# A change to a kernel

A Trainium2 kernel in raw Bass. Each change is traced through the code before it is run; then its result is given, and at the end why.

## The inputs

From the reference program:

~~~python
D_MODEL = 1024
BATCH = 1
SEQ = 512
DEPTH = 1
D_CONV = D_MODEL
CONV_WIDTH = 3
N_HEADS = 16
HEAD_DIM = 64
D_ATTN = N_HEADS * HEAD_DIM
ATTN_PATTERNS = ((128, 1), (512, 4), (2048, 16))
QB = 128
IN_COLS = 4 * D_CONV + 4 * D_ATTN + 2 * D_MODEL
EPS = 1e-6
NEG_INF = -1e30
FORCE_SCORE = 1e9
ROPE_THETA = 500000.0
Q_BLOCK = 128
A_HEADS = 8
A_KV_HEADS = 2
A_HEAD_DIM = 64
A_ROPE_DIM = A_HEAD_DIM // 4
CMP_LEN = 32
CMP_STRIDE = 16
CMP_HIDDEN = 256
SLC_LEN = 64
SLC_TOPK = 16
WINDOW = 512
A_WIDTH = A_HEADS * A_HEAD_DIM
A_KV_WIDTH = A_KV_HEADS * A_HEAD_DIM
B_HEADS = 8
Q_LORA = 256
KV_LORA = 128
B_NOPE = 64
B_ROPE = 32
B_V = 64
B_QK = B_NOPE + B_ROPE
B_WIDTH = B_HEADS * B_V
MIX_WIDTH = A_WIDTH + B_WIDTH
IN_SIZES = (A_WIDTH, A_KV_WIDTH, A_KV_WIDTH, A_KV_WIDTH, A_KV_WIDTH, A_KV_WIDTH, A_KV_WIDTH,
            3 * A_HEADS, Q_LORA, KV_LORA, B_ROPE)
IN_WIDTH = sum(IN_SIZES)
P_HEADS = 8
N_KEYS = 128
N_EXPERTS = N_KEYS * N_KEYS
P_KEY_DIM = 256
P_TOPK = 16
def setup_inputs(seed=0):
    out = dict(first_inputs(seed))
    for name, value in second_inputs(seed + 1).items():
        if name != "x":
            out[name + "_2"] = value
    return out
def setup_inputs(seed=0):
    import zlib
    import numpy as np
    out = dict(_drawn_inputs(seed))
    spreads = {}
    factors = {'norm_g': 3.433,
     'b_merge': 8.0,
     'norm1_gain_2': 3.031,
     'nsa_q_gain_2': 8.0,
     'nsa_kc_gain_2': 8.0,
     'nsa_ks_gain_2': 8.0,
     'nsa_kw_gain_2': 8.0,
     'mla_q_lora_gain_2': 5.789,
     'mla_kv_lora_gain_2': 5.125,
     'mla_q_gain_2': 6.065,
     'mla_k_gain_2': 5.643,
     'out_gain_a_2': 5.417,
     'out_gain_b_2': 5.332,
     'norm2_gain_2': 8.0,
     'peer_w_q_2': 5.375,
     'peer_sub_keys_2': 5.353,
     'peer_u_2': 5.925,
     'peer_v_2': 5.339}
    for name, (base, spread) in spreads.items():
        noise = np.random.default_rng([zlib.crc32(name.encode()), seed]).standard_normal(out[name].shape)
        drawn = base * np.exp(spread * noise) if base else spread * noise
        out[name] = __import__('jax').numpy.asarray(drawn.astype(out[name].dtype))
    for name, factor in factors.items():
        out[name] = (out[name] * factor).astype(out[name].dtype)
    return out
~~~

## The kernel

This version passes the check below. Parts that the changes do not touch are left out, as marked.

~~~python
from contextlib import ExitStack
import concourse.bass as bass
import numpy as np
from concourse import mybir
F32 = mybir.dt.float32
F32R = mybir.dt.float32r
BF16 = mybir.dt.bfloat16
I32 = mybir.dt.int32
U32 = mybir.dt.uint32
ALU = mybir.AluOpType
ACT = mybir.ActivationFunctionType
AX = mybir.AxisListType.X
P = 128
T = 512
TT = T // P
D = 1024
# ... lines 17 to 50 left out
N_CMP = 31
# ... lines 52 to 63 left out
def _consts():
    parts, at = [], 0
# ... lines 66 to 74 left out
    put("ident", np.eye(P))
# ... lines 76 to 115 left out
GAIN = dict(norm_g=0, final_g=8, b_merge=16, conv_w=32, norm1=56, q=64, kc=65, ks=66, kw=67,
            cq=68, ckv=70, mq=71, mk=72, out=73, norm2=81, pos=89, nope=121, width=122, half_width=123)
# ... lines 118 to 128 left out
def two_layer_kernel(nc, tiles, x_t, consts, gains, alibi, positions, cmp_w1, cmp_w2, w_uq, w_ukv,
                     sub_keys, peer_u, peer_v, gates_dram, acts_dram, out, out_rows):
    ctx = ExitStack()
    with ctx:
        def sem(name):
            return ctx.enter_context(nc.semaphore(name))
        KB = 1024
        base = nc.sbuf_base if isinstance(nc.sbuf_base, int) else 0
        base = (base + 255) // 256 * 256
        def at(name, place, shape, dt=F32):
            return nc.alloc_sbuf_tensor_at(name, shape, dt, offset=base + int(place))
# ... lines 140 to 160 left out
        rstd = cols("rstd", 64)
# ... lines 162 to 186 left out
        R = (place + 63) // 64 * 64
# ... lines 188 to 208 left out
        diag = at("diag", R + 86 * KB, [P, 2, P])
        pick = at("pick", R + 87 * KB, [P, 160])
        head_y = [at(f"head_y{n}", R + a * KB, [P, T]) for n, a in enumerate((40, 42))]
        head_m = [at(f"head_m{n}", R + a * KB, [P, T]) for n, a in enumerate((60, 86))]
# ... lines 213 to 219 left out
        krg = at("krg", R + 38 * KB, [P, T])
# ... lines 221 to 225 left out
        sqk = at("sqk", R + 68 * KB, [P, 2, T])
        sqc = at("sqc", R + 72 * KB, [P, 3, T])
        rope = at("rope", R + 78 * KB, [P, 4, T])
        pos_i = at("pos_i", R + 97.75 * KB, [P, T], I32)
        pos_f = at("pos_f", R + 99.75 * KB, [P, T])
        turns = at("turns", R + 94 * KB, [P, T])
        angle = at("angle", R + 90 * KB, [P, 2, T])
        angle_abs = at("angle_abs", R + 48 * KB, [P, 2, T])
        kp = at("kp", R + 90 * KB, [P, 2, CMP_LEN // 2, 2 * N_CMP])
        hid = at("hid", R + 72 * KB, [P, 4, 2 * N_CMP])
        hid_rows = at("hid_rows", R + 74 * KB, [P, 2, 256])
        vtb = at("vtb", R + 97.75 * KB, [P, 2, TT, P])
        rtmp = at("rtmp", R + 68 * KB, [P, 2, T])
        wuq = at("wuq", R, [P, 2, 8, P])
        wukv = at("wukv", R + 90 * KB, [P, 2, 8, 64])
        mv = at("mv", R + 10 * KB, [P, TT, T])
        sqb = at("sqb", R + 18 * KB, [P, 5, T])
        mq = at("mq", 64 * KB, [P, 8, T])
        mk = at("mk", 80 * KB, [P, 8, T])
        pair_prob = [[at(f"pair_prob{n}_{e}", R + a * KB, [P, QALL]) for e, a in enumerate(places)]
                     for n, places in enumerate([(18, 23), (28, 60), (65, 70), (0, 5)])]
        cprobT = at("cprobT", R + 76 * KB, [P, T])
        cmp_prob = cprob[:, :].rearrange("p (t e n) -> p t e n", t=TT, e=2)
        cmp_real = cmp_prob[:, :, :, 0:N_CMP]
        o_a = at("o_a", R + 33 * KB, [P, 4, T])
        o_b = at("o_b", R + 90 * KB, [P, 4, T])
        sqo = at("sqo", R + 78 * KB, [P, 4, T])
        pq = at("pq", R + 32 * KB, [P, TT, 16, P])
        sqf = at("sqf", R + 64 * KB, [P, 16, T])
        subk = at("subk", R + 16 * KB, [P, 16, P])
        ssb = at("ssb", R, [P, 16, P])
        srep = at("srep", R + 8 * KB, [P, 16, P])
        cand = at("cand", R + 24 * KB, [P, 8, 16, 16])
# ... lines 259 to 282 left out
        bank = [ctx.enter_context(nc.psum_tensor(f"bank{i}", [P, T], F32)) for i in range(8)]
        def k(name, rows=slice(0, P), cols=None):
            a, b = CONST[name]
            return con[rows, a:b] if cols is None else con[rows, a + cols.start:a + cols.stop]
        def g(name, j=0, rows=slice(0, P)):
            a = GAIN[name] + j
            return gain[rows, a:a + 1]
        ident, ones = k("ident"), k("ones")
# ... lines 291 to 299 left out
        diag_made, row_made, normed, hi_act, lo_act = (sem(s) for s in ("diag_made", "row_made", "normed", "hi_act", "lo_act"))
# ... lines 301 to 313 left out
        def S(name):
            if name not in named:
                named[name] = sem(name)
            return named[name]
# ... lines 318 to 325 left out
        def multiply(pe, j, hi, lo, before=None, chunks=range(KC), first=0):
# ... lines 327 to 329 left out
            for kc in chunks:
                w = slice(kc * P, (kc + 1) * P)
# ... lines 332 to 334 left out
                to, x, xl = bank[j.slot][:, 0:T - first], hi[:, kc, first:T], lo[:, kc, first:T]
                pe.matmul(to, wh, x, start=(kc == 0), stop=False)
                pe.matmul(to, wh, xl, start=False, stop=False)
                last = pe.matmul(to, wl, x, start=False, stop=(kc == KC - 1))
            if chunks[-1] == KC - 1:
                last.then_inc(job_done, 1)
        def result_of(eng, j):
            eng.wait_ge(job_done, j.n + 1 + RING)
        def was_taken(eng, j):
            eng.wait_ge(taken[j.slot], j.turn + 2)
        def turn(pe, out, x, unit):
            return pe.transpose(out, x, unit)
        def window(kind, r, rows=slice(0, P)):
            a = {"halves": 32, "one": 95, "two": 130}[kind] - r
# ... lines 349 to 356 stand in the diff
        half = [slice(0, 64), slice(64, P)]
        PAIRS = []
        for c in range(4):
            for b in range(2):
                PAIRS.append(dict(
                    q=[qh[half[e], c, :] for e in range(2)], k=[ksw[half[e], b, :] for e in range(2)],
                    v=[[vtb[:, b, kb, half[e]] for kb in range(TT)] for e in range(2)],
                    rq=(rq_a, 2 * c), gate=3 * c + 1 + b, first=(b == 0), last=False, cmp=c if b else None,
                    chunk=c, closes=(b == 1)))
        for j in range(4):
            PAIRS.append(dict(
                q=[mq[0:96, 2 * j + e, :] for e in range(2)], k=[mk[0:96, 2 * j + e, :] for e in range(2)],
                v=[[mv[:, kb, 64 * (2 * j + e):64 * (2 * j + e) + 64] for kb in range(TT)] for e in range(2)],
                rq=(rq_b, 2 * j), gate=None, first=True, last=True, cmp=None, chunk=4 + j, closes=True))
# ... lines 371 to 374 left out
        def pair_scores(pe, i, step):
            x = PAIRS[i]
            before = 3 * i + step - 2
            if i >= 8 and step == 0:
                pe.wait_ge(S("roped"), 15)
# ... lines 380 to 395 left out
        def pair_turn(pe, i, e):
            pe.wait_ge(S("p_scaled"), 8 * i + 4 * e + 4)
            for step in range(3):
# ... lines 399 to 401 left out
                for qt, col in PAIR_STEPS[step]:
                    for kb in range(qt + 1):
                        last = turn(pe, bank[4 + t % 2][:, col + kb * P:col + (kb + 1) * P],
                                    pair_prob[i % 4][e][:, QOFF[qt] + kb * P:QOFF[qt] + (kb + 1) * P], ident)
                last.then_inc(S("p_turned"), 1)
        def cmp_turn(pe, c):
# ... lines 408 to 411 left out
            for qt in range(TT):
                last = turn(pe, bank[7][0:64, qt * P:(qt + 1) * P], cprob[:, 64 * qt:64 * qt + 64], ident)
            last.then_inc(S("c_turned"), 1)
        def pair_mix(pe, i):
# ... lines 416 to 426 left out
            if x["cmp"] is not None:
                pe.wait_ge(S("c_copied"), x["cmp"] + 1)
                for e in range(2):
                    rows = slice(32 * e, 32 * e + N_CMP)
# ... lines 431 to 434 left out
        def turn_selection(pe, tt):
            pe.wait_ge(S("vals_step"), 3 * tt + 3)
            if tt:
                pe.wait_ge(S("sel_copied"), sel_copies(tt - 1))
                for n in range(3):
                    last = turn(pe, bank[4][:, n * P:(n + 1) * P], sel[:, n, :, :].rearrange("p h k -> p (h k)"), ident)
            else:
                last = turn(pe, bank[4][:, 0:P], idxf[:, :], ident)
# ... lines 443 to 479 left out
        def _(pool):
# ... lines 481 to 490 left out
            def power(n_ms, n):
                pool.wait_ge(ms_made, n_ms)
                pool.tensor_tensor(rstd[:, 0:n], ms[:, 0:n], neg_half[:, 0:n], ALU.pow).then_inc(rstd_made, 1)
# ... lines 494 to 505 left out
            pool.dma_start(pos_i[:, :], positions.broadcast_to((P, T))).then_inc(S("pos_w2_landed"), 16)
# ... lines 507 to 511 left out
            for n, (rows_, cols_) in enumerate([(slice(0, 64), slice(32, 33)), (slice(64, P), slice(33, 34)),
                                                (slice(0, P), slice(95, 96)), (slice(0, P), slice(130, 132))]):
# ... lines 514 to 582 left out
        def _(pe):
# ... lines 584 to 593 left out
            def scores(step):
                for qt, col in PAIR_STEPS[step]:
                    for e in range(2):
                        rows = slice(64 * e, 64 * e + 64)
                        pe.matmul(bank[FIRST_BANK[step][e]][:, col:col + QW[qt]], qT[rows, qt * P:(qt + 1) * P],
                                  kT[rows, 0:QW[qt]], start=True, stop=True).then_inc(scores_made, 1)
            def turn_probs(e):
                for step in range(3):
                    for qt, col in PAIR_STEPS[step]:
                        for kb in range(qt + 1):
                            last = turn(pe, bank[4 + step][:, col + kb * P:col + (kb + 1) * P],
                                                prob[:, e, QOFF[qt] + kb * P:QOFF[qt] + (kb + 1) * P], ident)
                    last.then_inc(probs_turned, 1)
            def mix_values():
                for qt in range(TT):
                    for kb in range(qt + 1):
                        at_ = QOFF[qt] + kb * P
                        for e in range(2):
                            rows = slice(64 * e, 64 * e + 64)
# ... lines 613 to 619 left out
            def two_heads(c, first=False):
# ... lines 621 to 639 left out
                for tt in range(TT):
                    last = turn(pe, bank[7][:, tt * P:(tt + 1) * P], vT[:, tt * P:(tt + 1) * P], ident)
# ... lines 642 to 679 left out
            for b in range(2):
                was_taken(pe, Job(J_D + 8 + b))
                for tt in range(TT):
                    last = turn(pe, bank[4 + b][:, tt * P:(tt + 1) * P], vsw[:, b, tt * P:(tt + 1) * P], ident)
                last.then_inc(S("vb_turned"), 1)
            pe.wait_ge(S("d_finished"), 4)
            for tt in range(TT):
                last = turn(pe, bank[6][:, tt * 24:(tt + 1) * 24], krg[0:24, tt * P:(tt + 1) * P],
                                    k("ident", slice(0, 24), slice(0, 24)))
            last.then_inc(S("gates_turned"), 1)
            halves = k("halves")
            def quarter(b, j, w, squares, first=False, last=False):
                return pe.matmul(bank[b][32 * j:32 * j + 32, :], w, squares, start=first, stop=last)
            pe.wait_ge(setup_done, 7)
            pe.wait_ge(S("d_finished"), 13)
            for j, (w, squares) in enumerate([(window("halves", 2), sqk[:, 0, :]), (window("halves", 2), sqk[:, 1, :]),
                                              (window("one", 2), sqc[:, 0, :]), (window("one", 2), sqc[:, 2, :])]):
                quarter(7, j, w, squares, first=True)
            quarter(7, 2, window("one", 2), sqc[:, 1, :])
            for j in range(4):
                last = quarter(7, j, window("halves", 0), sqq[:, j, :], last=True)
# ... lines 701 to 709 left out
            def rows_of(b, y, r, n, width):
                for e in range(n):
                    last = pe.matmul(bank[b][e * width:(e + 1) * width, :], ident[:, r + e:r + e + 1].broadcast_to((P, width)),
                                     y[:, :], start=True, stop=True)
                last.then_inc(row_made, 1)
            def turn_heads(b, y):
                for tt in range(TT):
                    last = turn(pe, bank[b][:, tt * P:(tt + 1) * P], y[:, tt * P:(tt + 1) * P], ident)
# ... lines 718 to 722 left out
            all_ = slice(0, P)
# ... lines 724 to 732 left out
            for kv in range(2):
                pe.wait_ge(S("hid_made"), kv + 1)
                for half in range(2):
                    last = turn(pe, bank[kv][:, 256 + 64 * half:256 + 64 * half + 2 * N_CMP],
                                        hid_rows[hid_at[kv], kv, half * P:(half + 1) * P],
                                        k("ident", hid_at[kv], hid_at[kv]))
# ... lines 739 to 741 left out
            for grp in range(2):
                for part in range(2):
                    pe.matmul(bank[3][64 * grp:64 * grp + 64, 0:N_CMP], w2s[:, 0, part, :],
                              hid[:, part, grp * N_CMP:(grp + 1) * N_CMP], start=(part == 0), stop=(part == 1))
            for grp in range(2):
                for part in range(2):
                    last = pe.matmul(bank[3][32 * grp:32 * grp + N_CMP, 64 + 64 * grp:128 + 64 * grp],
                                     hid[:, 2 + part, grp * N_CMP:(grp + 1) * N_CMP], w2s[:, 1, part, :],
                                     start=(part == 0), stop=(part == 1))
            last.then_inc(S("kc_step"), 1)
            pe.wait_ge(S("latents"), 2)
            rows_of(6, head_y[0], 2, 2, 64)
            pe.wait_ge(S("latents"), 3)
            rows_of(7, head_y[0], 34, 2, 64)
            def kc_squares():
                pe.wait_ge(S("kc_step"), 5)
                pe.matmul(bank[3][0:N_CMP, 384:386], kc_sq[:, :], halves, start=True, stop=True).then_inc(ssq_made, 1)
            def kc_rows():
                pe.wait_ge(diag_made, 2)
                for grp in range(2):
                    last = pe.matmul(bank[3][64 * grp:64 * grp + 64, 256:256 + N_CMP], ones[0:N_CMP, 0:64],
                                     diag[0:N_CMP, grp, 0:N_CMP], start=True, stop=True)
                last.then_inc(row_made, 1)
            def kc_rotate():
# ... lines 766 to 778 stand in the diff
                        last = pe.matmul(b[:, :], wuq[:, c, p, :], cqr[:, c, :], start=(c == 0), stop=(c == 1))
                elif p < 12:
                    j = p - 8
                    last = pe.matmul(b[:, :], wukv[:, 0, 2 * j:2 * j + 2, :].rearrange("p h d -> p (h d)"), ckvr[:, :],
                                     start=True, stop=True)
                else:
                    tt = p - 12
                    last = pe.matmul(b[:, :], ckvr[:, tt * P:(tt + 1) * P],
# ... lines 787 to 793 stand in the diff
                    else:
                        quarter(6, j, window("halves", 2), sqb[:, j, :])
                if part == 2:
                    pe.wait_ge(S("kr_step"), 1)
                    for j in range(4):
                        last = quarter(6, j, window("two", 2, slice(64, 96)), sqb[64:96, 4, :], last=True)
                last.then_inc(S("mla_sums_made"), 1)
            product(0)
            rotate(2, all_, k("rot64"), qh[:, 2, :])
            kc_squares()
            product(1)
            rotate(3, all_, k("rot64"), qh[:, 3, :])
            product(2)
            pe.wait_ge(S("kw_normed"), 2)
# ... lines 808 to 829 stand in the diff
            pe.wait_ge(S("head_step"), 10)
            turn_heads(7, head_y[1])
            for i in range(len(PAIRS)):
                if i + 2 < len(PAIRS):
                    pair_scores(pe, i + 2, 0)
                    pair_scores(pe, i + 2, 1)
                if i < 8:
                    if i == 0:
                        pe.wait_ge(S("rq_made"), 2)
                    else:
                        pe.wait_ge(S("mk_normed"), i)
                    if i >= 2:
                        pe.wait_ge(S("c_copied"), i // 2)
                    rows_of(7, head_y[1], K_ROW(i), 1, 96)
# ... lines 844 to 871 left out
            for m, chunk in enumerate((0, 6, 7)):
# ... lines 873 to 880 left out
            for kc in range(KC):
                to = bank[4 + kc // 4][:, (kc % 4) * P:(kc % 4 + 1) * P]
                pe.matmul(to, act_hi[:, kc, 0:P].bitcast(F32), ident, start=(kc % 4 == 0), stop=False)
                last = pe.matmul(to, act_lo[:, kc, 0:P].bitcast(F32), ident, start=False, stop=(kc % 4 == 3))
# ... lines 885 to 931 left out
            mine = slice(DT, T)
            def add_residual(dc):
                return pe.matmul(bank[dc][:, mine], res[:, dc, 0:P], ident, start=False, stop=False)
            def v_job(grp, dc):
# ... lines 936 to 946 left out
                for kc in range(KC):
                    w = slice(kc * P, (kc + 1) * P)
# ... lines 949 to 967 left out
            for grp in range(GROUPS):
                for dc in range(KC):
# ... lines 970 to 973 left out
                    if jj == V_WEIGHTS + 3:
                        pe.wait_ge(h0_step, 2)
                        pe.wait_ge(S("summed"), KC)
                        turn(pe, bank[7][:, 0:P], udot[:, :], ident).then_inc(h0_step, 1)
# ... lines 978 to 980 left out
        def _(act):
# ... lines 982 to 1000 left out
            act.activation(rstd[:, 0:1], k("eps"), ACT.Abs_reciprocal_sqrt)
# ... lines 1002 to 1005 left out
            def exps(c, e):
                act.wait_ge(negmax_made, c + 1)
                for qt in range(TT):
                    s = slice(QOFF[qt], QOFF[qt] + QW[qt])
# ... lines 1010 to 1085 left out
            def copy(dst, src, sm, scale=1.0):
                act.activation(dst, src, ACT.Copy, scale=scale).then_inc(sm, 1)
            def square(dst, src, sm):
                act.activation(dst, src, ACT.Square).then_inc(sm, 1)
# ... lines 1090 to 1098 left out
            for m in range(14):
# ... lines 1100 to 1108 left out
                if m < 2:
                    square(sqc[:, m, :], cqr[:, m, :], done)
                elif m == 2:
                    square(sqc[:, 2, :], ckvr[:, :], done)
                elif m == 3:
                    act.activation(krg[0:32, :], krg[0:32, :], ACT.Tanh, scale=0.5).then_inc(done, 1)
                elif m in (6, 7):
                    square(sqk[:, m - 6, :], ksw[:, m - 6, :], done)
                elif m >= 10:
                    square(sqq[:, m - 10, :], qh[:, m - 10, :], done)
                    act.wait_ge(done, 2 * m - 13)
                    copy(qh[:, m - 10, :], qh[:, m - 10, :], done, g("q"))
            for b in range(2):
                act.wait_ge(S("vb_turned"), b + 1)
                copy(vtb[:, b, :, :], bank[4 + b][:, :].rearrange("p (t v) -> p t v", t=TT), S("vtb_copied"))
            for m in (12, 13):
                make_hi(act, Job(J_D + m).ahead(RING))
            act.wait_ge(ssq_made, 1)
            head_root(0, 7, g("width"), g("half_width"))
            for kv in range(2):
                act.wait_ge(S("hidden_made"), kv + 1)
                act.activation(hid_rows[hid_at[kv], kv, :], bank[kv][hid_at[kv], 0:256],
                               ACT.Gelu_apprx_tanh).then_inc(S("hid_made"), 1)
            for kv in range(2):
                act.wait_ge(S("hid_turned"), kv + 1)
                copy(hid[:, 2 * kv:2 * kv + 2, :],
                     bank[kv][:, 256:384].rearrange("p (h n) -> p h n", h=2)[:, :, 0:2 * N_CMP], S("hid_copied"))
            act.wait_ge(S("kc_step"), 1)
            copy(kcr[:, :], bank[3][:, 0:N_CMP], S("kc_step"))
            square(kc_sq[:, :], bank[3][:, 0:N_CMP], S("kc_step"))
            for grp in range(2):
# ... lines 1140 to 1151 stand in the diff
                        act.wait_ge(S("mla_sums_made"), 1)
                    square(sqb[0:96, p % 4, :], b[0:96, :], S("prod_taken"))
                elif p < 12:
                    for e in range(2):
                        copy(mk[0:64, 2 * (p - 8) + e, :], b[half[e], :], S("set_aside"), g("nope", 0, half[e]))
                    act.wait_ge(S("mla_sums_made"), 2)
                    square(sqb[:, p - 8, :], b[:, :], S("prod_taken"))
                else:
# ... lines 1160 to 1167 stand in the diff
                for qt in range(TT):
                    s = slice(QOFF[qt], QOFF[qt] + QW[qt])
                    n = pair_col(i, e, qt)
                    act.activation(pair_prob[i % 4][e][:, s], pair_prob[i % 4][e][:, s], ACT.Exp,
                                   bias=negmax[:, n:n + 1], accum_out=den[:, n:n + 1]).then_inc(S("p_exp"), 1)
            def cmp_exp(c):
                act.wait_ge(S("c_soft"), 4 * c + 3)
                act.activation(cmp_real, cmp_real, ACT.Exp).then_inc(S("c_soft"), 1)
            def pair_copy(i, e):
                for step in range(3):
                    t = 6 * i + 3 * e + step
                    a, n = PAIR_AT[step]
                    act.wait_ge(S("p_turned"), t + 1)
                    copy(pair_prob[i % 4][e][:, a:a + n], bank[4 + t % 2][:, 0:n], S("p_copied"))
            def cmp_copy(c):
                act.wait_ge(S("c_turned"), c + 1)
                if c:
                    act.wait_ge(S("p_mixed"), 2 * c)
                copy(cprobT[0:64, :], bank[7][0:64, :], S("c_copied"))
            def pair_out(i):
                x = PAIRS[i]
                if x["closes"]:
                    act.wait_ge(S("p_mixed"), i + 1)
                    c = x["chunk"]
                    if c == 4:
                        act.wait_ge(sums_made, 4)
                    square(sqo[:, c % 4, :], bank[6][:, :], S("o_squared"))
                    copy(o_a[:, c, :] if c < 4 else o_b[:, c - 4, :], bank[6][:, :], S("o_taken"))
            pair_exp(0, 0)
            pair_exp(0, 1)
            for i in range(len(PAIRS)):
                for e in range(2):
                    if i + 1 < len(PAIRS):
                        pair_exp(i + 1, e)
                        if e and PAIRS[i + 1]["cmp"] is not None:
                            cmp_exp(PAIRS[i + 1]["cmp"])
                    if e == 0 and i >= 2:
                        pair_out(i - 2)
# ... lines 1206 to 1211 stand in the diff
            for c in range(4):
                act.wait_ge(normed, 2 * KC + c + 1)
                copy(act_hi[:, c, :], o_a[:, c, :], hi_act)
            pair_out(len(PAIRS) - 1)
            root(5, 1, 7, 512)
            for c in range(4, 8):
                act.wait_ge(normed, 2 * KC + c + 1)
                copy(act_hi[:, c, :], o_a[:, c, :] if c < 4 else o_b[:, c - 4, :], hi_act)
            for m in range(8):
                if m + RING < 8 + AHEAD:
                    make_hi(act, Job(J_E + m).ahead(RING))
                was_taken(act, Job(J_E + m))
                square(sq[:, m, :], res[:, m, :], sq_made)
            root(6, 0, 4, D)
            for c in range(8):
                act.wait_ge(normed, 3 * KC + c + 1)
                copy(act_hi[:, c, :], hg[:, c, :], hi_act)
            for m in range(16):
# ... lines 1230 to 1232 left out
                copy(pq[:, :, m, :], bank[j.slot][:, :].rearrange("p (t q) -> p t q", t=TT), S("set_aside"))
                square(sqf[:, m, :], bank[j.slot][:, :], taken[j.slot])
# ... lines 1235 to 1243 left out
            def scale_routes(tt):
# ... lines 1245 to 1247 left out
                for h in range(8):
                    act.activation(ssb[:, 2 * h:2 * h + 2, :],
                                   bank[4 + h // 2][:, (h % 2) * 256:(h % 2) * 256 + 256].rearrange("p (a n) -> p a n", a=2),
                                   ACT.Copy, scale=rstd[:, tt * 8 + h:tt * 8 + h + 1]).then_inc(S("routes_scaled"), 1)
            def copy_selection(tt):
                act.wait_ge(S("sel_turned"), tt + 1)
                if tt == 0:
                    copy(idxT[:, :], bank[4][:, 0:P], S("sel_copied"))
                else:
                    to = slice((tt - 1) * P, tt * P)
                    copy(selT[:, 0:3, to], bank[4][:, 0:3 * P].rearrange("p (n t) -> p n t", n=3), S("sel_copied"))
                    copy(selT[:, 3:5, to], bank[4][:, P:3 * P].rearrange("p (n t) -> p n t", n=2), S("sel_copied"), -1.0)
            def widen(tt, half):
                act.wait_ge(S("i16_made"), tt + 2)
                ii = i16f[:, :, :].rearrange("p (h a) k -> p h a k", a=2)[:, :, half, :]
                act.activation(i_wide[tt // 2][:, 8 * half:8 * half + 8, :, :],
                               ii.unsqueeze(3).broadcast_to((P, 8, 16, 16)), ACT.Copy).then_inc(S("i_widened"), 1)
# ... lines 1265 to 1267 left out
            for h in range(2):
                copy(xtok[:, 4 * h:4 * h + 4, :], bank[4 + h][:, :].rearrange("p (k d) -> p k d", k=4), S("x_step"))
# ... lines 1270 to 1293 left out
            def weighted_hot(q):
# ... lines 1295 to 1300 left out
                for at_, (gi, x) in enumerate(spots):
# ... lines 1302 to 1334 left out
            mine = slice(DT, T)
            for grp in range(GROUPS):
                last = grp == GROUPS - 1
                for dc in range(KC):
# ... lines 1339 to 1347 left out
                    if jj == V_WEIGHTS + 4:
                        act.wait_ge(h0_step, 3)
                        act.wait_ge(S("spread_zeroed"), 2)
                        for h in range(2):
# ... lines 1352 to 1354 left out
                            copy(diagonal, bank[7][:, 0:P].rearrange("p (j r) -> p j r", j=4)[:, :, 16 * h:16 * h + 16],
                                 h0_step)
            act.wait_ge(S("quads_done"), P // 4)
            for dc in range(KC):
                act.wait_ge(S("summed"), KC + dc + 1)
                act.dma_start(out[:, dc, :], res[:, dc, P:T]).then_inc(stored, 16)
                copy(xtok[:, dc, :], bank[dc][:, mine], h0_step)
# ... lines 1362 to 1365 left out
        def _(dve):
# ... lines 1367 to 1416 left out
            def scale_probs(c, e):
# ... lines 1418 to 1420 left out
                for qt in range(TT):
                    s = slice(QOFF[qt], QOFF[qt] + QW[qt])
# ... lines 1423 to 1528 left out
            def angles(j):
# ... lines 1530 to 1543 left out
                for part in TWO_PI:
                    dve.wait_ge(v, n)
                    dve.scalar_tensor_tensor(out=angle[:, j, :], in0=turns[:, :], scalar=-part,
# ... lines 1547 to 1551 left out
            d_places = [cqr[:, 0, :], cqr[:, 1, :], ckvr[:, :], krg[:, :], None, None, ksw[:, 0, :], ksw[:, 1, :],
# ... lines 1553 to 1565 left out
            for m in range(1, 14):
# ... lines 1567 to 1573 left out
                if m == 7:
                    dve.wait_ge(S("rope_made"), 6)
                    dve.wait_ge(S("shifted"), 32)
                    for kv in range(2):
                        for grp in range(2):
# ... lines 1579 to 1582 left out
                            pos = gain[:, at0:at0 + CMP_LEN // 2].unsqueeze(2).broadcast_to((P, CMP_LEN // 2, N_CMP))
# ... lines 1584 to 1598 left out
            def kc_newton():
                y, m, t, step = rstd[0:N_CMP, 0:2], ms[0:N_CMP, 0:2], prod[0:N_CMP, 0:2], S("kc_root")
                dve.wait_ge(step, 2)
                dve.tensor_tensor(t, y, y, ALU.mult).then_inc(step, 1)
                dve.wait_ge(step, 3)
                dve.scalar_tensor_tensor(out=t, in0=t, scalar=-0.5, in1=m, op0=ALU.mult, op1=ALU.mult).then_inc(step, 1)
                dve.wait_ge(step, 4)
                dve.scalar_tensor_tensor(out=y, in0=t, scalar=1.5, in1=y, op0=ALU.add, op1=ALU.mult)\
                    .then_inc(rstd_made, 1)
                dve.wait_ge(rstd_made, 1)
# ... lines 1609 to 1619 left out
            def apply_rope(r_, x, rows=slice(0, P), table=0):
                dve.wait_ge(S("rot_made"), r_ + 1)
                if r_ >= 2:
                    dve.wait_ge(S("roped"), r_ - 1)
# ... lines 1624 to 1628 left out
                dve.tensor_tensor(x, x, tmp, ALU.add).then_inc(S("roped"), 1)
            def rope_rows(n, x):
                low, high = slice(64, 96), slice(96, P)
                tmp = rtmp[low, n % 2, :]
                dve.wait_ge(S("roped"), 6 + n - 1)
                dve.tensor_tensor(tmp, x[high, :], rope[high, 3, :], ALU.mult).then_inc(S("rope_half"), 1)
                dve.tensor_tensor(x[low, :], x[low, :], rope[low, 2, :], ALU.mult).then_inc(S("rope_half"), 1)
                dve.wait_ge(S("rope_half"), 6 + 2 * n + 2)
                dve.tensor_tensor(x[low, :], x[low, :], tmp, ALU.add).then_inc(S("roped"), 1)
# ... lines 1638 to 1652 left out
            def kc_norm():
                dve.wait_ge(row_made, 6)
                dve.scalar_tensor_tensor(out=kcr[:, :], in0=kcr[:, :], scalar=g("kc"), in1=bank[3][:, 256:256 + N_CMP],
                                         op0=ALU.mult, op1=ALU.mult).then_inc(S("kc_step"), 1)
            def at_ends(j):
                t = rope[:, j, :]
                return bass.AP(tensor=t.tensor, offset=t.offset + CMP_LEN - 1,
                               ap=[list(t.ap[0]), [CMP_STRIDE, N_CMP]])
            def kc_rope():
                dve.wait_ge(S("kc_step"), 7)
                dve.tensor_tensor(kc_tmp[:, :], bank[3][:, 320:320 + N_CMP], at_ends(1), ALU.mult).then_inc(S("kc_step"), 1)
                dve.tensor_tensor(kcr[:, :], kcr[:, :], at_ends(0), ALU.mult).then_inc(S("kc_step"), 1)
                dve.wait_ge(S("kc_step"), 9)
                dve.tensor_tensor(kcr[:, :], kcr[:, :], kc_tmp[:, :], ALU.add).then_inc(S("kc_step"), 1)
            both = slice(64, P)
            dve.wait_ge(S("kr_step"), 1)
# ... lines 1669 to 1686 stand in the diff
                rq, h = x["rq"]
                dve.wait_ge(S("p_scores"), 3 * i + step + 1)
                if step == 0 and i >= 4:
                    dve.wait_ge(S("p_mixed"), i - 3)
                for e in range(2):
                    for qt, col in PAIR_STEPS[step]:
                        n = pair_col(i, e, qt)
                        dve.tensor_tensor_reduce(out=pair_prob[i % 4][e][:, QOFF[qt]:QOFF[qt] + QW[qt]],
                                                 in0=score_bank(i, step, e)[:, col:col + QW[qt]],
                                                 in1=causal[:, T - QW[qt]:T],
                                                 scale=rq[:, qt * 8 + h + e:qt * 8 + h + e + 1], scalar=LOWEST,
                                                 op0=ALU.add, op1=ALU.max,
                                                 accum_out=mx[:, n:n + 1]).then_inc(S("p_masked"), 1)
                if step == 0 and x["cmp"] is not None:
                    c = x["cmp"]
                    if c:
                        dve.wait_ge(S("c_turned"), c)
                    for e in range(2):
                        by = rq[:, :].rearrange("p (t h) -> p t h", t=TT)[:, :, h + e:h + e + 1]
                        dve.tensor_tensor(cmp_real[:, :, e, :],
                                          score_bank(i, step, e)[:, 384:512]
                                          .rearrange("p (t n) -> p t n", t=TT)[:, :, 0:N_CMP],
                                          by.broadcast_to((P, TT, N_CMP)), ALU.mult).then_inc(S("c_scaled_in"), 1)
                if step == 2:
                    a = pair_col(i, 0, 0)
                    dve.wait_ge(S("p_masked"), 8 * i + 8)
                    dve.tensor_scalar(negmax[:, a:a + 8], mx[:, a:a + 8], -1.0, None, ALU.mult)\
                        .then_inc(S("p_negmax"), 1)
                    if x["cmp"] is not None:
                        cmp_mask(x["cmp"])
            def by_head(t, a=24):
                return t[:, a:a + 8].rearrange("p (t e) -> p t e", t=TT)
            def cmp_mask(c):
                n = 3 * c
                dve.wait_ge(S("c_scaled_in"), 2 * c + 2)
                dve.tensor_tensor(cmp_real, cmp_real, cmask.rearrange("p (t n) -> p t n", t=TT).unsqueeze(2)
                                  .broadcast_to((P, TT, 2, N_CMP)), ALU.add).then_inc(S("c_soft"), 1)
# ... lines 1724 to 1726 left out
                dve.tensor_tensor(cmp_real, cmp_real, by_head(mx).unsqueeze(3).broadcast_to((P, TT, 2, N_CMP)),
                                  ALU.subtract).then_inc(S("c_soft"), 1)
            def cmp_scale(c):
                step = S("c_step")
                dve.wait_ge(S("c_soft"), 4 * c + 4)
                dve.tensor_reduce(by_head(den), cmp_real, AX, ALU.add).then_inc(step, 1)
                dve.wait_ge(step, 4 * c + 1)
                dve.reciprocal(inv[:, 24:32], den[:, 24:32]).then_inc(step, 1)
                dve.wait_ge(step, 4 * c + 2)
                dve.tensor_tensor(by_head(factor), by_head(inv), gates_of(3 * c), ALU.mult).then_inc(step, 1)
                dve.wait_ge(step, 4 * c + 3)
                dve.tensor_scalar(factor[:, 24:26], factor[:, 24:26], k("valid"), None, ALU.mult).then_inc(step, 1)
                dve.wait_ge(step, 4 * c + 4)
# ... lines 1740 to 1752 stand in the diff
                return gate[:, :].rearrange("p (t e n) -> p t e n", t=TT, e=2)[:, :, :, n:n + 1]\
                    .rearrange("p t e n -> p t (e n)")
            def pair_scale(i):
                x, a = PAIRS[i], pair_col(i, 0, 0)
                dve.wait_ge(S("p_exp"), 8 * i + 8)
                dve.reciprocal(inv[:, a:a + 8], den[:, a:a + 8]).then_inc(S("p_inv"), 1)
                by = inv
                dve.wait_ge(S("p_inv"), i + 1)
                if x["gate"] is not None:
                    dve.tensor_tensor(by_head(factor, a), by_head(inv, a), gates_of(x["gate"]), ALU.mult)\
                        .then_inc(S("p_factor"), 1)
                    dve.wait_ge(S("p_factor"), i + 1)
                    by = factor
                for e in range(2):
                    for qt in range(TT):
                        s = slice(QOFF[qt], QOFF[qt] + QW[qt])
# ... lines 1769 to 1773 left out
            for step in range(3):
                pair_mask(1, step)
# ... lines 1776 to 1779 left out
            for i in range(len(PAIRS)):
# ... lines 1781 to 1783 left out
                if i + 2 < len(PAIRS):
                    for step in range(3):
                        pair_mask(i + 2, step)
# ... lines 1787 to 1828 left out
            dve.tensor_copy(counts[:, :, :], iota[:, 0:16].unsqueeze(2).broadcast_to((P, 16, 16)))\
# ... lines 1830 to 1832 left out
            for tt in range(TT):
# ... lines 1834 to 1865 left out
                then(dve.tensor_tensor(cand[:, :, :, :], vv[:, :, 0, :].unsqueeze(3).broadcast_to((P, 8, 16, 16)),
                                       vv[:, :, 1, :].unsqueeze(2).broadcast_to((P, 8, 16, 16)), ALU.add))
# ... lines 1868 to 1887 left out
                dve.tensor_tensor(sel[:, 2, :, :], vals[:, :, :], vals[:, :, 0:1].broadcast_to((P, 8, 16)), ALU.subtract)\
# ... lines 1889 to 1898 left out
                then(dve.tensor_tensor(eq[:, :, :, :],
                                       caf[:, :, :, :].rearrange("p a h k -> p (a h) k").unsqueeze(2).broadcast_to((P, 16, 16, 16)),
                                       counts[:, :, :].unsqueeze(1).broadcast_to((P, 16, 16, 16)), ALU.is_equal))
# ... lines 1902 to 1920 left out
                dve.tensor_tensor(weights, sel[:, 2, :, :], vsum[:, 1, :].unsqueeze(2).broadcast_to((P, 8, 16)),
# ... lines 1922 to 1932 left out
            for q in range(DT // 8):
                for gi in (2 * q, 2 * q + 1):
# ... lines 1935 to 1941 left out
                    dve.tensor_tensor(hot[:, slot:slot + 4, 0, :], iota.unsqueeze(1).broadcast_to((P, 4, P)),
                                      selT[:, 0, t:t + 4].unsqueeze(2).broadcast_to((P, 4, P)),
# ... lines 1944 to 1996 left out
def lay_out(i):
    f = {k: np.asarray(v) for k, v in i.items()}
    w_in = _weights(f["w_in"][0])
    part = {n: w_in[8 * j:8 * j + 8] for j, n in enumerate("xc bg cg zc q k v za gc ga".split())}
    woc, woa, wo = (_weights(f[n][0]) for n in ("w_out_conv", "w_out_attn", "w_o"))
    a = np.stack([part[n] for n in "q k v xc cg bg zc za".split()], 1).reshape(64, P, D)
    b = np.stack([part["gc"], woc, part["ga"], woa], 1).reshape(32, P, D)
# ... lines 2004 to 2008 left out
    krg = np.zeros((D, P), w2.dtype)
    krg[:, 0:24] = gt
    krg[:, 64:96] = kr
    krg[:, 96:112], krg[:, 112:128] = kr[:, 16:], kr[:, :16]
    d = np.concatenate([cq, ckv, krg, kc[:, :64], vc[:, :64], kc[:, 64:], vc[:, 64:], ks, kw, vs, vw, qh], 1)
# ... lines 2014 to 2035 left out
    put("mq", with_rotated(f["mla_q_gain_2"][0])[:, None])
    put("mk", with_rotated(f["mla_k_gain_2"][0])[:, None])
# ... lines 2038 to 2077 left out
~~~

## The check

Each version is built for the chip and then run in the instruction-level simulator with its race detector on. The run must end, and the outputs must be finite and agree with the reference within bounds. A version can fail by a data race, a semaphore race, a deadlock, NaN or inf, wrong values, a read of memory that it has not written, or a refusal by the build. The simulator fills memory that was never written with NaN and refuses most reads of bytes that still belong to an earlier tile.

## Change 1, to the kernel above

~~~diff
--- before.py
+++ after.py
@@ -349,8 +349,9 @@
             return pick[rows, a:a + 32]
         def of_heads(t):
             return t[:, :].rearrange("p (t j r) -> p t j r", t=TT, j=4)[:, :, :, 0:2]
-        def product_bank(p):
-            return bank[p % 2 + (4 if p >= 4 else 0)]
+        PRODUCTS = [0, 1, 2, 3, 4, 5, 6, 7, 8, 12, 9, 13, 10, 14, 11, 15]
+        def product_bank(s):
+            return bank[s % 2 + (4 if s >= 4 else 0)]
         def K_ROW(h):
             return 32 * (h // 2) + 2 + h % 2
         hid_at = [slice(0, 2 * N_CMP), slice(64, 64 + 2 * N_CMP)]
@@ -766,13 +767,13 @@
                 pe.wait_ge(S("kc_step"), 6)
                 pe.matmul(bank[3][:, 320:320 + N_CMP], k("rot64"), kcr[:, :], start=True, stop=True)\
                     .then_inc(S("kc_step"), 1)
-            def product(p):
-                b = product_bank(p)
-                if p >= 2:
-                    pe.wait_ge(S("prod_taken"), p - 1)
-                if p == 0:
+            def product(s):
+                b, p = product_bank(s), PRODUCTS[s]
+                if s >= 2:
+                    pe.wait_ge(S("prod_taken"), s - 1)
+                if s == 0:
                     pe.wait_ge(S("w_mla_landed"), 32)
-                if p == 4:
+                if s == 4:
                     pe.wait_ge(S("rot_used"), 6)
                 if p < 8:
                     for c in range(2):
@@ -787,7 +788,7 @@
                                      wukv[:, 1, :, :].rearrange("p h d -> p (h d)"), start=True, stop=True)
                 last.then_inc(S("prod_made"), 1)
             def product_sums(part):
-                pe.wait_ge(S("prod_taken"), 4 * part + 4)
+                pe.wait_ge(S("prod_taken"), (4, 8, 15)[part])
                 for j in range(4):
                     if part < 2:
                         last = quarter(6, j, window("one", part, slice(0, 96)), sqb[0:96, j, :], first=(part == 0))
@@ -808,22 +809,23 @@
             rotate(4, all_, k("rot64"), ksw[:, 0, :])
             product(3)
             rotate(5, all_, k("rot64"), ksw[:, 1, :])
-            for p in range(4, 16):
-                product(p)
-                if p in (4, 8, 12):
-                    product_sums(p // 4 - 1)
-                if p == 6:
+            for s in range(4, 16):
+                product(s)
+                if s in (4, 8):
+                    product_sums(s // 4 - 1)
+                if s == 5:
                     kc_rows()
-                if p == 8:
+                if s == 7:
                     kc_rotate()
-                if p == 12:
+                if s == 9:
                     pe.wait_ge(S("roped"), 6)
                     pe.wait_ge(S("rq_made"), 1)
                     pair_scores(pe, 0, 0)
-                if p == 13:
+                if s == 11:
                     pe.wait_ge(S("kc_step"), 10)
                     pair_scores(pe, 0, 1)
             pair_scores(pe, 0, 2)
+            product_sums(2)
             for step in range(3):
                 pair_scores(pe, 1, step)
             pe.wait_ge(S("prod_taken"), 16)
@@ -1140,12 +1142,12 @@
                 rows = slice(32 * grp, 32 * grp + N_CMP)
                 copy(vcs[rows, 64 * grp:64 * grp + 64], bank[3][rows, 64 + 64 * grp:128 + 64 * grp], S("kc_step"))
             square(sqb[64:96, 4, :], krg[64:96, :], S("kr_step"))
-            for p in range(16):
-                if p == 4:
+            for s, p in enumerate(PRODUCTS):
+                if s == 2:
                     act.wait_ge(S("kc_root"), 1)
                     act.activation(rstd[0:N_CMP, 0:2], ms[0:N_CMP, 0:2], ACT.Abs_reciprocal_sqrt).then_inc(S("kc_root"), 1)
-                act.wait_ge(S("prod_made"), p + 1)
-                b = product_bank(p)
+                act.wait_ge(S("prod_made"), s + 1)
+                b = product_bank(s)
                 if p < 8:
                     copy(mq[:, p, :], b[:, :], S("set_aside"), g("mq"))
                     if p >= 4:
@@ -1160,8 +1162,11 @@
                     copy(mv[:, p - 12, :], b[:, :], S("prod_taken"))
             act.wait_ge(S("mla_sums_made"), 3)
             head_root(1, 6, 1.0 / 96, -0.5 / 96)
-            act.wait_ge(S("roped"), 7)
-            copy(mk[64:96, :, :], krg[64:96, :].unsqueeze(1).broadcast_to((32, 8, T)), S("kr_step"))
+            def shared_rows(h):
+                if h == 0:
+                    act.wait_ge(S("roped"), 7)
+                copy(mk[64:96, h, :], krg[64:96, :], S("kr_step"))
+            shared_rows(0)
             def pair_exp(i, e):
                 if e == 0:
                     act.wait_ge(S("p_negmax"), i + 1)
@@ -1206,6 +1211,8 @@
                     pair_copy(i, e)
                 if PAIRS[i]["cmp"] is not None:
                     cmp_copy(PAIRS[i]["cmp"])
+                if i + 1 < 8:
+                    shared_rows(i + 1)
                 if i == 10:
                     root(4, 0, 7, 512)
             pair_out(len(PAIRS) - 2)
@@ -1669,18 +1676,6 @@
             dve.tensor_scalar(krg[both, :], krg[both, :], g("mk", 0, both), None, ALU.mult).then_inc(S("kr_step"), 1)
             dve.wait_ge(S("kr_step"), 2)
             rope_rows(0, krg)
-            for h in range(8):
-                dve.wait_ge(S("prod_taken"), h + 1)
-                rope_rows(1 + h, mq[:, h, :])
-                if h == 1:
-                    kc_newton()
-                    for grp in range(2):
-                        dve.tensor_scalar(diag[0:N_CMP, grp, 0:N_CMP], k("ident", slice(0, N_CMP), slice(0, N_CMP)),
-                                          rstd[0:N_CMP, grp:grp + 1], None, ALU.mult).then_inc(diag_made, 1)
-                if h == 4:
-                    kc_norm()
-                if h == 6:
-                    kc_rope()
             causal, cmask = k("causal"), k("cmp_mask")
             def pair_mask(i, step):
                 x = PAIRS[i]
@@ -1740,13 +1735,27 @@
                 dve.tensor_tensor(cmp_real, cmp_real, by_head(factor).unsqueeze(3).broadcast_to((P, TT, 2, N_CMP)),
                                   ALU.mult).then_inc(S("c_scaled"), 1)
             dve.wait_ge(S("rq_made"), 1)
+            for h in range(8):
+                dve.wait_ge(S("prod_taken"), h + 1)
+                rope_rows(1 + h, mq[:, h, :])
+                if h == 0:
+                    kc_newton()
+                    for grp in range(2):
+                        dve.tensor_scalar(diag[0:N_CMP, grp, 0:N_CMP], k("ident", slice(0, N_CMP), slice(0, N_CMP)),
+                                          rstd[0:N_CMP, grp:grp + 1], None, ALU.mult).then_inc(diag_made, 1)
+                if h == 2:
+                    kc_norm()
+                if h == 4:
+                    kc_rope()
+                    pair_mask(0, 0)
+                if h == 5:
+                    pair_mask(0, 1)
+                if h == 6:
+                    pair_mask(0, 2)
             dve.wait_ge(S("c_padded"), 1)
-            for step in range(3):
-                pair_mask(0, step)
             head_newton(1)
             def scale_head(h):
-                if h == 0:
-                    dve.wait_ge(S("kr_step"), 3)
+                dve.wait_ge(S("kr_step"), 3 + h)
                 dve.wait_ge(row_made, 7 + h + 1)
                 dve.tensor_tensor(mk[0:96, h, :], mk[0:96, h, :], bank[7][0:96, :], ALU.mult).then_inc(S("mk_normed"), 1)
             def gates_of(n):
~~~

### Trace

1. The diff, in order.
 - `PRODUCTS` and `product_bank(s)`: bank by position (0/1 for s<4, then 4/5); products 8..15 interleave as 8,12,9,13,10,14,11,15.
 - `product(s)`: waits on `prod_taken`, `w_mla_landed`, `rot_used` by position.
 - `product_sums`: thresholds (4, 8, 15); it reads `sqb` and accumulates in bank 6.
 - PE loop: `kc_rows` at s=5, `kc_rotate` at 7, `pair_scores(0,0)` at 9, `pair_scores(0,1)` at 11; `product_sums(2)` moves after `pair_scores(pe, 0, 2)`.
 - ACT loop: same order; root at s=2.
 - ACT `shared_rows(h)`: one `mk` copy per head, `kr_step` 3..10.
 - ACT pair loop: `shared_rows(i + 1)` for i<7.
 - DVE: the rope loop moves below the `pair_mask` definition, after `rq_made`; `kc_newton`/`kc_norm`/`kc_rope` at h=0/2/4; `pair_mask(0, 0..2)` at h=4, 5, 6, before `c_padded`.
 - `scale_head(h)`: waits `kr_step` at 3 + h.

2. Product ring. ACT gives one `prod_taken` per position. `product(s)` waits for s-1: s=2 waits 1 (bank 0 taken), s=9 waits 8 (position 7, bank 5), s=15 waits 14 (position 13, bank 5). Position parity gives the bank, and ACT uses the same `product_bank(s)`, so both sides agree. The change of banks at s=4 keeps `rot_used` 6. Closed.

3. Are the thresholds of `product_sums` right? Products 8, 9, 10, 11 stand at positions 8, 10, 12, 14. Their squares end at `prod_taken` 9, 11, 13, 15, so 15 covers the last one. Parts 0 and 1 wait 4 and 8 as before. ACT's p=4 waits `mla_sums_made` 1 and p=8 waits 2, both issued by PE at s=4 and s=8 before any wait on later products. Closed.

4. Could the new root at s=2 deadlock? ACT stops with `prod_taken` at 2. PE can then pass `product(2)` (needs 1) and `product(3)` (needs 2), and `kc_squares` comes after `product(0)`; its `kc_step` 5 comes from ACT before the loop. The line that raises `kc_root` to 1 is left out. DVE's visible loop starts `kc_newton` at h=0, needing `prod_taken` 1 and `kc_root` 2. No cycle shows.

5. Other DVE waits by hand.
 - h=0 gives `diag_made` 2, which `kc_rows` at s=5 takes.
 - h=2 needs `row_made` 6 from `kc_rows`; `kc_norm` gives `kc_step` 6.
 - PE `kc_rotate` at s=7 gives 7; h=4 `kc_rope` brings 10.
 - `pair_mask(0, 0)` needs `p_scores` 1, issued at s=9 with `prod_taken` 8.
 - s=11 finds `kc_step` 10, so `p_scores` 2 follows.
 The `rq_made` 1 producer is left out, but none of the printed rope lines raise it. `cmp_mask` is not called for pair 0, whose `cmp` is None since b=0. No deadlock here.

6. Which memory does the earlier `pair_mask(0, ...)` write? Its line: `out=pair_prob[i % 4][e][:, QOFF[qt]:QOFF[qt] + QW[qt]]`. For i=0 the places are (18, 23): `pair_prob0_0` starts at R+18 KB, `pair_prob0_1` at R+23 KB. The turns of a pair cover qt+1 blocks of 128 for four qt, so 1+2+3+4 = 10 blocks, 1280 fp32, 5 KB each. Together they cover R+18 to R+28 KB.
 `sqb = at("sqb", R + 18 * KB, [P, 5, T])` is 5*512*4 = 10240 bytes, also R+18 to R+28 KB. The two coincide exactly.

7. Was this aliasing ordered before the change? Old PE ran `product_sums(2)` at p=12 before `pair_scores(pe, 0, 0)`. `pair_mask(0, 0)` waits `dve.wait_ge(S("p_scores"), 3 * i + step + 1)`, and those scores follow the last reads of `sqb` in PE order (MATMULs start and complete in program order by the Trainium skill's TensorE page). So the score semaphore covered the last `sqb` reads.

8. What orders it now? `pair_scores(pe, 0, 0)` is at s=9. Then the following are still outstanding:
 - ACT squares for p=9 (`sqb[:, 1]`, R+20..22), p=10 (R+22..24), p=11 (R+24..26), at positions 10, 12 and 14;
 - PE's reads in `product_sums(2)` of `sqb[:, 0..3]` and of `sqb[64:96, 4, :]`, the squares of `krg`.
 DVE at h=4 has waited only for `prod_taken` 5 and then `p_scores` 1; h=5 and h=6 add 6 and 7, and `p_scores` 2 and 3. None concerns `mla_sums_made`; `if step == 0 and i >= 4` skips the `p_mixed` wait for i=0. ACT's `square(sqb[:, p - 8, :], ...)` waits only `prod_made` and `mla_sums_made` 2, neither following DVE's masks.

9. Could a left-out wait save it? A wait inside lines 380 to 395 of `pair_scores` may hold PE on earlier masks. With `before = 3 * i + step - 2`, `pair_scores(0, 2)` looks back at index 0, mask (0,0). Such a wait puts mask (0,0) before `product_sums(2)`: it makes the overwriting certain rather than preventing it. To protect `sqb`, `pair_scores(0, 2)` would have to follow `product_sums(2)`, but the diff places it ahead: `pair_scores(pe, 0, 2)` then `product_sums(2)`. Mask (0,2) needs `p_scores` 3, posted just before those reads, and runs on DVE while PE reads the same bytes. Nothing printed orders them.

10. The three masks of pair 0 cover both tiles entirely, 10 KB on 128 partitions, so every live `sqb` slice is hit. `sqb[:, 0]` from p=8 and the `krg` squares in slice 4 may hold masked scores when summed; or ACT's late squares may land on masked scores. Either way the heads' sums for k, or the probabilities of pair 0, would be wrong as well.

11. Remaining places.
 - `shared_rows`: `kr_step` goes 1 (ACT), 2 (DVE), then 3+h for head h; `scale_head(h)` waits exactly that and `shared_rows(i+1)` writes another head's slice. ACT's first copy waits `roped` 7. Closed.
 - Bank 6 stays open as an accumulation across the pair scores; `score_bank` is left out, so whether it names bank 6 cannot be read. Banks 4, 5 and 7 have other named uses.
 - `pair_scores(0, 1)` still waits `kc_step` 10. Closed.

12. Weighing. Ring, thresholds and counts hold. The move of `product_sums(2)` behind the first pair's scores, with the masks drawn earlier, breaks the ordering that protected `sqb` from `pair_prob[0]`. DVE writes race with ACT writes and PE reads of R+18..R+28 KB on every schedule. Wrong values would follow from it, yet the unordered accesses are met first by the race detector. The forecast is a data race in SBUF.

Verdict before the run: it fails with a data race (chance of passing: 4 in 100).

### Result

The version failed with a data race.

~~~text
RaceCondition: Single-core race (core 0)
WRITE(pair_prob0_0_140) without proper synchronization with prior op WRITE(sqb_137) which is Activation instruction #433, but this WRITE is only synchronized with Activation instructions through #430.
Prior Instruction I-13862 : ACT Activation wait:S[mla_sums_made]>=2 out=[dt.float32@sqb_137_set:[[2560, 128], [1, 512]]] in=[dt.float32@bank4_set:[[512, 128], [1, 512]], 0, 1, 0] func=ActivationFunctionType.Square  update:S[prod_taken]++1
Current Instruction I-17496 : DVE TENSOR_TENSOR_REDUCE_ADD_MAX wait:S[p_scores]>=1 out=[dt.float32@pair_prob0_0_140_set:[[1280, 128], [1, 128]], dt.float32@mx_61_set:[[32, 128], [1, 1]]] in=[dt.float32@bank0_set:[[512, 128], [1, 128]], dt.float32@con_55_set+904:[[1156, 128], [1, 128]], -300000000000000000000000000000000000000, dt.float32@rq_a_67_set:[[32, 128], [1, 1]]] isa_opcode=174 verify=True op_name=TENSOR_TENSOR_REDUCE_ADD_MAX rd1_en=True subdim=0 shape=CustomDveShape.TTSS imm2=0.0 row=1 perf_max=0 stateful=False 
~~~

## Trying a fix

Step 8 found it: ACT #433 is the square of product 8 from `bank4` into `sqb`; DVE, covered only through #430, starts mask (0,0) into `pair_prob0_0` on `p_scores` 1. The masks need `mla_sums_made` 3, and step 9's look-back demands `product_sums(2)` before `pair_scores(pe, 0, 2)`.

~~~diff
--- before.py
+++ after.py
@@ -825,6 +825,6 @@
                     pe.wait_ge(S("kc_step"), 10)
                     pair_scores(pe, 0, 1)
+            product_sums(2)
             pair_scores(pe, 0, 2)
-            product_sums(2)
             for step in range(3):
                 pair_scores(pe, 1, step)
@@ -1748,4 +1748,5 @@
                 if h == 4:
                     kc_rope()
+                    dve.wait_ge(S("mla_sums_made"), 3)
                     pair_mask(0, 0)
                 if h == 5:
~~~

`mla_sums_made` 3 follows `prod_taken` 15, `kr_step` 1 and PE's last `sqb` reads, so all three masks of pair 0 come after every use of those bytes. The sums need nothing from DVE after `kc_rope`, so no wait cycle shows. The interleaved products and the two early score steps stay. What remains is a fault the first one hid: left-out score banks beside open bank 6, or a left-out wait in `pair_scores`. Chance of passing: 85 in 100.

The patched version failed with a data race.

~~~text
RaceCondition: Single-core race (core 0)
WRITE(o_a_149) without proper synchronization with prior op READ(krg_115) which is Activation instruction #573, but this WRITE is only synchronized with Activation instructions through #570.
Prior Instruction I-14075 : ACT Activation out=[dt.float32@mk_139_set+265728:[[4096, 32], [1, 512]]] in=[dt.float32@krg_115_set+32768:[[512, 32], [1, 512]], 0, 1, 0] func=ActivationFunctionType.Copy  update:S[kr_step]++1
Current Instruction I-14083 : ACT Activation out=[dt.float32@o_a_149_set+1024:[[2048, 128], [1, 512]]] in=[dt.float32@bank6_set:[[512, 128], [1, 512]], 0, 1, 0] func=ActivationFunctionType.Copy  update:S[o_taken]++1
~~~

### A second try, on top of the first

The `sqb` race is gone; a second fault that it hid shows. The prior op is ACT #573, `shared_rows(7)`: `mk` offset 265728 is 64*4096 + 7*512. The write is `pair_out(5)`, for offset 1024 is `o_a[:, 2]`, R+37 to R+39 KB, while `krg` holds R+38 to R+40. The change moved this copy into ACT's pair loop, to the end of i=6; `pair_out(5)` follows at i=7. Program order on ACT is no proof of completion, and its waits reach only #570. The writer needs `kr_step` 10: 1 from ACT, 2 from DVE, 3 to 10 from the eight copies. The wait belongs at chunk 2, the first to touch `krg`; it also covers chunk 3 at R+39 to R+41. Chunks 0 and 1 end at R+37.

~~~diff
--- before.py
+++ after.py
@@ -1195,4 +1195,6 @@
                     act.wait_ge(S("p_mixed"), i + 1)
                     c = x["chunk"]
+                    if c == 2:
+                        act.wait_ge(S("kr_step"), 10)
                     if c == 4:
                         act.wait_ge(sums_made, 4)
~~~

All eight copies stand ahead of `pair_out(5)` on ACT, and the last increment brings `kr_step` to exactly 10, so the wait is satisfiable and orders every `krg` read before the write. DVE's waits at 3 + h are untouched. The run had already reached pair 5's output, so the early part is cleared. The remaining risk is a later reuse of memory whose order rested on the old, earlier copy into `mk`. Chance of passing: 86 in 100.

The patched version passed the check.

The run confirms both orderings in the simulator; the patched version was not run on a chip. The patch cures both races. It gives up the overlap of pair 0's masks with the last squares, and the place of `pair_scores(pe, 0, 2)` ahead of the sums. The first try's "step 9's look-back demands" guesses at left-out lines of `pair_scores`: step 9 says only that such a wait may stand there. No run tested that swap alone.

## Why change 1 failed

The waits or explicit drains that stand before an engine's write to shared SBUF bytes have, taken together, to follow every write and every read of those bytes by their former tenant; the code's aliasing and the detector give this rule. Before the change, `product_sums(2)` stood ahead of `pair_scores(pe, 0, 0)`, so `p_scores` 1 covered every use of `sqb`.

The second fault has the same rule within one engine: the detector does not take ACT's program order as completion of an earlier read, so a wait or an explicit drain has to reach it. Before the change one copy read `krg` ahead of the pair loop, and DVE's `scale_head(0)` waited for it with `kr_step` 3, far ahead of the first write to `o_a`.

A chip would likely be harmed by the first fault (not run): the Trainium skill's overview says engines run in parallel and order only through semaphores, so DVE can overwrite squares that PE has still to sum. For the second, nothing shown settles whether a chip would meet it.

The trace in hindsight. The forecast was right, for the right cause. Steps 6 to 8 decided it: the exact overlap, the old order, and its loss. Step 8's list of outstanding ACT squares names p=9, 10 and 11 but not p=8, the reported one, whose `prod_taken` 9 lies beyond the 8 that PE awaited; step 10 mentions that slice. Step 9 weighed left-out lines in `pair_scores`; the verdict did not need them. Step 11 closed `shared_rows` after checking `mk` and the counts, without following its reads of `krg` into the bytes of `o_a`; the first try's run showed that race. The results settle that no unseen wait covers the first mask or, without the added wait, the write to `o_a[:, 2, :]`. The doubt about bank 6 is settled for steps 0 and 1 of pair 0's scores, which the patched version still issues while the sums are open; step 2 now follows the sums.

To carry over. When a consumer's early issue is moved ahead of another buffer's last reads, or those reads are moved later, check whether a later output tile aliases that buffer and whether the waits ahead of its writer still follow both the writers and the readers of the shared bytes, even on the same engine.
